# A change to a kernel

A Trainium2 kernel in raw Bass. Each change is traced through the code before it is run; then its result is given, and at the end why.

## The inputs

From the reference program:

~~~python
D_MODEL = 1024
BATCH = 1
SEQ = 512
DEPTH = 2
CHUNK = 64
N_MIXERS = 4
RMS_EPS = 1e-6
A_HEADS = 16
A_HEAD_DIM = D_MODEL // A_HEADS
A_WIDTH = A_HEADS * A_HEAD_DIM
A_LEFT_CHUNKS = 8
A_BAND = (A_LEFT_CHUNKS + 1) * CHUNK
A_MAX_REL = 256
A_REL_SIZE = (CHUNK - 1) + A_MAX_REL + 1
SG_FF = 6 * D_MODEL
SG_HALF = SG_FF // 2
SG_GROUPS = 8
SG_WINDOW = 128
GLA_HEADS = 4
GLA_KEY_WIDTH = D_MODEL // 2
GLA_VALUE_WIDTH = D_MODEL
GLA_DK = GLA_KEY_WIDTH // GLA_HEADS
GLA_DV = GLA_VALUE_WIDTH // GLA_HEADS
GLA_GATE_RANK = 16
GLA_TAU = 16.0
GLA_IN_WIDTH = 2 * GLA_KEY_WIDTH + 2 * GLA_VALUE_WIDTH + GLA_GATE_RANK
SB_HEADS = 16
SB_HEAD_DIM = D_MODEL // SB_HEADS
SB_WIDTH = SB_HEADS * SB_HEAD_DIM
SB_BLOCK = 128
FFN_HIDDEN = 4 * D_MODEL
DEPTH_2 = 1
ATTN_WIDTH = 512
N_HEADS = 8
HEAD_DIM = 64
N_KV_GROUPS = 2
HEADS_PER_GROUP = N_HEADS // N_KV_GROUPS
KV_WIDTH = N_KV_GROUPS * HEAD_DIM
CMP_LEN = 32
CMP_STRIDE = 16
CMP_HIDDEN = 256
SEL_BLOCK = 64
SEL_TOPN = 16
def setup_inputs(seed=0):
    out = dict(first_inputs(seed))
    for name, value in second_inputs(seed + 1).items():
        if name != "x":
            out[name + "_2"] = value
    return out
def setup_inputs(seed=0):
    import zlib
    import numpy as np
    out = dict(_drawn_inputs(seed))
    spreads = {}
    factors = {'norm_mix': 3.529,
     'a_q_gain': 8.0,
     'a_k_gain': 8.0,
     'a_rel_bias': 3.118,
     'b_v_gain': 6.637,
     'b_b_s': 5.618,
     'b_ada_2': 8.0,
     'norm_g_2': 8.0,
     'q_norm_g_2': 8.0,
     'k_cmp_norm_g_2': 21.679,
     'k_slc_norm_g_2': 8.0,
     'k_win_norm_g_2': 8.0,
     'cmp_pos_k_2': 8.0,
     'cmp_pos_v_2': 8.0,
     'cmp_w1_k_2': 6.278,
     'cmp_w2_k_2': 6.613,
     'ssm_a_re_2': 64.0,
     'ssm_a_im_2': 64.0,
     'ssm_log_dt_2': 64.0,
     'ssm_b_re_2': 64.0,
     'ssm_b_im_2': 64.0,
     'ssm_c_re_2': 64.0,
     'ssm_c_im_2': 64.0,
     'glu_w_2': 3.521,
     'glu_b_2': 200.0}
    for name, (base, spread) in spreads.items():
        noise = np.random.default_rng([zlib.crc32(name.encode()), seed]).standard_normal(out[name].shape)
        drawn = base * np.exp(spread * noise) if base else spread * noise
        out[name] = __import__('jax').numpy.asarray(drawn.astype(out[name].dtype))
    for name, factor in factors.items():
        out[name] = (out[name] * factor).astype(out[name].dtype)
    return out
~~~

## The kernel

This version passes the check below. Parts that the changes do not touch are left out, as marked.

~~~python
import concourse.bass as bass
from concourse import mybir
from concourse.alu_op_type import AluOpType as ALU
from contextlib import ExitStack
import math
F32 = mybir.dt.float32
F32R = mybir.dt.float32r
ACT = mybir.ActivationFunctionType
AX = mybir.AxisListType
P = 128
T = 512
D = 1024
KT = D // P
TT = T // P
HT = T // 2
SLAB = 2048
BIG = 1e30
EPS = 1e-6
# ... lines 19 to 42 left out
PRODUCTS = 7
PAIR_BANKS = 10, 6
S_PAIRS = S_BV + 2 * BV_PLAIN
# ... lines 46 to 49 left out
ADA_TILES = 48
# ... lines 51 to 63 left out
G_ALL, CH, ST, L = 32, 16, 64, 8
NCH = T // L
GB = 8
NBLK = G_ALL // GB
# ... lines 68 to 75 stand in the diff
        sems = {}
        def sem(name):
            if name not in sems:
                sems[name] = ctx.enter_context(nc.semaphore(name))
            return sems[name]
# ... lines 81 to 107 left out
        ones = seq("ones", [P, P])
        eps = seq("eps", [P, 1])
# ... lines 110 to 179 left out
        h_qn = at("h_qn", 48 * K, [P, TT, 512])
        h_sq = at("h_sq", 56 * K, [P, TT, 512])
        h_qr = at("h_qr", 56 * K, [P, TT, 512])
        h_kn = at("h_kn", 64 * K, [P, TT, 256])
        h_kr = at("h_kr", 68 * K, [P, TT, 256])
# ... lines 185 to 217 left out
        U = at("U", placed[0], [NCH, GB, L * CH])
# ... lines 219 to 237 left out
        dsk = seq("dsk", [P, 2, CH])
# ... lines 239 to 251 left out
        s5_t = at("s5_t0", 125 * K, [P, TAB_W]), at("s5_t1", 16 * K, [P, TAB_W])
        Tz = at("Tz0", 125 * K + 4 * TAB_W, [P, GB, L * CH]), at("Tz1", 16 * K + 4 * TAB_W, [P, GB, L * CH])
        UT = at("UT", 80 * K, [P, G_ALL, NCH])
# ... lines 255 to 258 left out
        wst = at("wst", 88 * K, [P, GB, NCH])
# ... lines 260 to 272 left out
            def add(self, name, n=1):
                self.at[name] = self.at.get(name, 0) + n
                return self(name)
            def base(self, name):
                return self.at.get(name, 0)
# ... lines 278 to 286 left out
        def ps_of(c):
            return ps[c.base("bank") % 8]
        def wait(eng, name, value):
            if not isinstance(value, int) or value > 0:
                eng.wait_ge(sem(name), value)
        A_WALK = [("p", 0), ("p", 1), ("x", 0), ("p", 2), ("x", 1), ("p", 3), ("x", 2), ("v", 0)]
        UNITS_A = [(h + par, it) for h in range(0, A_HEADS, 2) for it in range(TT) for par in range(2)]
        UNITS_H = [(i, it, br, g) for i in range(4) for it in range(TT) for br in (1, 2) for g in range(H_GROUPS)]
        NUA, NUH = len(UNITS_A), len(UNITS_H)
# ... lines 296 to 309 left out
        U_STEPS = {step: (n // 3, n % 3) for n, step in enumerate((8, 16, 18, 20, 27, 29, 38, 40, 49, 51, 58, 60))}
# ... lines 311 to 318 stand in the diff
        ZA_READ = len(SIDE_A.starts) + 1 + H_USES.index(SIDE_H.starts[1]) + 1
# ... lines 320 to 322 left out
        def _(sp):
# ... lines 324 to 339 left out
            for pair in range(BV_PAIRS):
                b11, b21, b12, b22 = PAIR_BUFS[pair]
                first, slab = S_PAIRS + PRODUCTS * pair, S_PAIRS + 4 * pair
                def load(name, buf, slab):
                    sp.dma_start(st_raw[buf], I["slabs"][slab]).then_inc(sem(LOADS[pair][name][0]), 16)
                if pair == 0:
                    load("12", b12, slab + 2)
                    load("22", b22, slab + 3)
                    sp.wait_ge(sem("lo_done"), first - 1)
                    load("11", b11, slab)
                    sp.wait_ge(sem("lo_done"), first)
                    load("21", b21, slab + 1)
                else:
                    sp.wait_ge(sem("lo_done"), first - PRODUCTS + 4)
                    load("11", b11, slab)
                    sp.wait_ge(sem("lo_done"), first - PRODUCTS + 5)
                    load("12", b12, slab + 2)
                    sp.wait_ge(sem("lo_done"), first - PRODUCTS + 6)
                    load("22", b22, slab + 3)
                    sp.wait_ge(sem("lo_done"), first - PRODUCTS + 7)
                    load("21", b21, slab + 1)
                sp.wait_ge(sem("lo_done"), first + 3)
# ... lines 362 to 367 left out
            for n, slab in enumerate(H_SLABS):
# ... lines 369 to 371 left out
                else:
                    first, half = slab
                    sp.dma_start(w_raw[:, n % 2, :].rearrange("p (s c) -> p s c", s=2),
                                 I["slabs"][S_HQ + first:S_HQ + first + 2, :, D * half:D * half + D].rearrange("s p c -> p s c"))\
# ... lines 376 to 379 left out
            sp.wait_ge(sem("stored"), 16 * KT)
# ... lines 381 to 388 stand in the diff
                        gp.wait_ge(sem("ada_used"), k - 1)
                    gp.dma_start(ada_raw[:, k % 2, :], I["ada"][k]).then_inc(sem(f"ada_in{k % 2}"), 16)
            gp.wait_ge(sem("pair_in7"), 32)
            gp.dma_start(cond[:, 1, :], I["c"][1:2, :].to_broadcast([P, D])).then_inc(sem("c_in1"), 16)
            ada(ADA_FIRST, 16 + ADA_QKV)
            gp.wait_ge(sem("xp_full"), 12)
            for h in range(A_HEADS):
                if h >= 4:
                    gp.wait_ge(sem("s_done"), 2 * TT * (h // 2 - 1))
                gp.dma_start(a_bias[:, h % 4, :], I["a_bias"][h]).then_inc(sem(f"bias_in{h % 4}"), 16)
# ... lines 399 to 401 left out
            def s5_tables(layer):
                first = 48 if layer == 0 else 2 * ADA_TILES
# ... lines 404 to 406 left out
                for b in range(2):
                    blk, k = 2 * layer + b, first + 2 * b * per
                    if blk % 2:
                        gp.wait_ge(sem("tab_done"), blk)
                    mine = slice(0, 3 * GB), slice(3 * GB, 3 * GB + 4 * GB * CH)
                    for q in range(2):
                        for f, cols in zip((3, 4), mine):
                            n = (cols.stop - cols.start) // (2 * f)
                            fields = lambda a: a[:, cols].rearrange("p (f g) -> p f g", f=f)
# ... lines 416 to 423 stand in the diff
                    gp.wait_ge(sem("ktp_done"), blk + 1)
                    for g in range(GB):
                        row = KTp[32 * (g // 2):32 * (g // 2) + CH, g % 2, 0:L * CH]
                        gp.dma_start(tz_d[blk][:, g, :].rearrange("(j c) m -> c j m", c=CH), bass.AP(row.tensor, row.offset, [row.ap[0], [CH, L], [1, L * CH]]))\
                          .then_inc(sem("s5_stored"), 16)
                    ada(k + per + early + 2, k + per + middle + 2)
                    gp.wait_ge(sem("tab_done"), blk + 1)
                    gp.dma_start(tab_d[blk], s5_tab[:]).then_inc(sem("s5_stored"), 16)
                    ada(k + per + middle + 2, k + 2 * per + (0 if b else 2))
            gp.wait_ge(sem("slab_used"), S_FFN0)
            s5_tables(0)
            gp.wait_ge(sem("lo_done"), S_PAIRS + PRODUCTS * (BV_PAIRS - 1) + 5)
            gp.wait_ge(sem("s5_stored"), 16 * (L + 1) * 2)
            gp.dma_start(b_ws[:], I["b_ws"]).then_inc(sem("bws_in"), 16)
            gp.dma_start(b_bs[:], I["b_bs"][0:1].to_broadcast([P, SG_GROUPS, P])).then_inc(sem("bws_in"), 16)
            gp.wait_ge(sem("lo_done"), S_PAIRS + PRODUCTS * (BV_PAIRS - 1) + 6)
            ada(64, 2 * ADA_TILES)
            gp.wait_ge(sem("slab_used"), S_FFN1 + EXTRA)
            s5_tables(1)
            gp.wait_ge(sem("ada_used"), N_ADA)
            gp.wait_ge(sem("s5_stored"), 16 * (L + 1) * NBLK)
            small = [("h_cmask", h_cmask), ("h_flag", h_flag), ("cos", cos), ("sin", sin), ("qg_b", qg_b), ("kg_b", kg_b),
                     ("wg", wg), ("posT", posT), ("w2c", w2c), ("kcg_b", kcg_b), ("h_mask", h_mask), ("glu_b", glu_b)]
            for name, tile in small:
                gp.dma_start(tile[:], I[name]).then_inc(sem("h_in"), 16)
            for b in range(NBLK):
                if b == 0:
                    gp.wait_ge(sem("side_free"), H_READ)
                elif b == 1:
# ... lines 453 to 460 stand in the diff
            mm = nc.tensor.matmul
            def bank(full=False):
                wait(pe, "acc_free", c("bank", -7))
                b = ps_of(c)
                c.add("bank")
                return b
            def three(o, w, x, start, stop, weights_move=False, resumed=False):
                for n, (a, b) in enumerate(((0, 0), (0, 1), (1, 0))):
                    l, r = (x[a], w[b]) if weights_move else (w[a], x[b])
                    last = mm(o, l, r, start=start and n == 0, stop=stop and n == 2, skip_group_check=resumed)
                return last
            def slab_t(x, nk=KT, tiles=2, ready=None, first=True, final=True, after=None, banks=None, n=T, begun=None):
                s = c.base("slab") % 2
                wait(pe, "lo_done", c("slab", 1))
# ... lines 475 to 491 left out
            def panel_natural(between=None):
                bs = [bank() for _ in range(TT)]
                for half in range(2):
                    s = c.base("slab") % 2
                    wait(pe, "lo_done", c("slab", 1))
# ... lines 497 to 509 left out
            def panel_pair(pair):
                b0 = c.base("bank")
                y, z, x = ([ps[(b0 + 2 * j + t) % 8] for t in range(2)] for j in range(3))
                def product(n, to, left, before):
                    s = c.base("slab") % 2
                    wait(pe, "lo_done", c("slab", 1))
                    first = n in (0, 1, 3)
# ... lines 517 to 530 left out
                def y_free(t):
                    pe.wait_ge(sem("acc_free"), b0 - 7 + t)
# ... lines 533 to 688 left out
            def side(plan, s, pair):
                for burst in range(plan.bursts):
# ... lines 691 to 694 left out
                    if burst == 0:
                        if plan.slab(s):
                            wait(pe, "lo_done", c("slab", 1))
                        wait(pe, "side_free", base[0])
# ... lines 699 to 749 left out
            def first_panel():
                bs = [bank() for _ in range(TT)]
                for k in range(KT):
                    s = k // 4
                    if k % 4 == 0:
                        wait(pe, "lo_done", s + 1)
# ... lines 756 to 760 left out
                        if k == KT - 1 and t < TT - 1:
                            last.then_inc(sem("acc_full"), 1)
# ... lines 763 to 769 stand in the diff
                pe.wait_ge(sem("qn_done"), TT * (p + 1))
                for b in range(4):
                    transposes([a_qn[:, p % 2, t, b * P:(b + 1) * P] for t in range(TT)], "xp_full")
            for kind, p in A_WALK:
                if kind == "p" and p == 0:
                    first_panel()
                elif kind == "p":
                    panel_natural()
                elif kind == "v":
# ... lines 779 to 794 left out
            def first_out(k):
                sl = c.base("slab") % 2
                if k == 0:
                    pe.wait_ge(sem("s_done"), NUA)
                    wait(pe, "lo_done", c("slab", 1))
# ... lines 800 to 842 left out
            slab_t(H)
# ... lines 844 to 851 stand in the diff
                for half in range(2):
                    s = c.base("slab") % 2
                    wait(pe, "lo_done", c("slab", 1))
# ... lines 855 to 860 left out
                    if (kind, half) == (0, 0):
                        for i in range(4):
                            transposes([h_qn[:, t, i * P:(i + 1) * P] for t in range(TT)], "hx_full")
                        for i in range(2):
                            transposes([h_kr[:, t, i * P:(i + 1) * P] for t in range(TT)], "hx_full")
                    if (kind, half) == (1, 0):
                        for i in range(4):
# ... lines 868 to 874 stand in the diff
            pe.wait_ge(sem("acc_free"), c("bank"))
            wait(pe, "side_free", base[0])
            base[0] += 1
            for kind in range(2):
                for g in range(H_GROUPS):
                    for m in range(2):
                        col = (kind * 2 + g) * HD
                        last = mm(ps[7][0:CMP_PAD, col:col + HD], hdn[:, kind, m, g * CMP_PAD:(g + 1) * CMP_PAD], w2c[:, kind, m, :],
# ... lines 883 to 887 left out
            def turn_u(b, part):
                pe.wait_ge(sem("side_free"), base[0])
                base[0] += 1
                if part < 2:
                    src = [uT[:, b, :].rearrange("p (n j) -> p j n", j=L)[:, 4 * part + 3 - j, :] for j in range(4)]
                else:
                    src = [U[:, g, :] for g in range(8)]
# ... lines 895 to 912 left out
            def compressed_out(i):
                pe.wait_ge(sem("side_free"), C_COPIED[i])
                for it in range(TT):
# ... lines 916 to 928 stand in the diff
                    i, it, br, _ = UNITS_H[s]
                    n, ts = P * (it + 1), slice(it * P, (it + 1) * P)
                    if s >= 2:
                        pe.wait_ge(sem("hs_done"), s - 1)
                    for g in range(H_GROUPS):
                        r = slice(HD * g, HD * g + HD)
                        last = mm(ps[(s + g) % 3][:, 0:n], hqr[r, i, ts], hk[r, br - 1, 0:n], start=True, stop=True)
# ... lines 936 to 946 left out
                if u >= 0 and s % 2 == 0:
# ... lines 948 to 951 left out
                    for j in range(it + 1):
                        for g in range(H_GROUPS):
                            vc = slice((br - 1) * P + g * HD, (br - 1) * P + (g + 1) * HD)
                            last = mm(ps[5 + i % 2][HD * g:HD * g + HD, it * P:(it + 1) * P], hv[:, j, vc],
                                      h_pt[:, (u + g) % 3, j * P:(j + 1) * P], start=it == 0 and br == 1 and j == 0, stop=False, skip_group_check=True)
# ... lines 957 to 965 stand in the diff
                    pe.wait_ge(sem("side_free"), base[0])
# ... lines 967 to 972 left out
                    compressed(*CMP_STEPS[s])
# ... lines 974 to 979 stand in the diff
                for j in range(4):
                    cols = slice(j * P, (j + 1) * P)
                    for q, g, o in halves:
                        mm(o[:, cols], UT[:, blk * GB + g + j, :], Tz[blk % 2][:, g + j, :], start=True, stop=False)
                    for q, g, o in halves:
                        mm(o[:, cols], v_a[:, g + j, :], t["Hc"][:, g + j, CH:], start=False, stop=False)
                    for q, g, o in halves:
                        last = mm(o[:, cols], v_b[:, g + j, :], t["Hs"][:, g + j, CH:], start=False, stop=True)
# ... lines 988 to 991 left out
            def attention_part(o):
                if o % 4 == 0:
                    wait(pe, "lo_done", c("slab", 1))
# ... lines 995 to 1002 left out
            def turn_y(pair):
# ... lines 1004 to 1025 stand in the diff
            attention_part(7)
            turn_y(1)
            wait(pe, "lo_done", c("slab", 1))
# ... lines 1029 to 1039 left out
            for slot in range(2):
                wait(pe, "lo_done", c("slab", 1))
# ... lines 1042 to 1055 left out
        def _(act):
            c = Count()
            A = nc.scalar.activation
            def split():
# ... lines 1060 to 1064 left out
                wait(act, "slab_used", c("split", -1))
                A(w_hi[s][:], w_raw[:, s, :], ACT.Copy).then_inc(sem("hi_done"), 1)
                c.add("split")
                c.add("raw")
            def split_product(pair, n):
# ... lines 1070 to 1080 left out
                A(w_hi[s][:], raw, ACT.Copy).then_inc(sem("hi_done"), 1)
                c.add("split")
            def high_sum(i, n):
                act.wait_ge(sem("st_sums"), n)
                A(sum_hi[:, i, :, :].rearrange("p k t -> p (k t)"), sum_raw(i), ACT.Copy).then_inc(sem("sum_hi"), 1)
            def panel_pair(pair):
# ... lines 1087 to 1095 left out
                def keep(n, t, bank, to):
                    filled(n, t)
                    A(to, bank[t][:], ACT.Copy).then_inc(sem("st_kept"), 1)
# ... lines 1099 to 1154 left out
                c.add("bank", tiles)
# ... lines 1156 to 1176 left out
            def square(o, half):
# ... lines 1178 to 1180 left out
                if o == 0:
                    to = acc[:]
                elif o == KT - 1:
                    to = sq7[:, ts]
                else:
                    wait(act, "nacc", 9 * (c.base("tails") - 1) + i - 2)
                    to = sq_x[:, i % 2, 0:T if half is None else HT]
                A(to, xT[:, o, ts], ACT.Square).then_inc(sem("nsq"), 1)
# ... lines 1189 to 1211 left out
            def root(half):
# ... lines 1213 to 1215 left out
                A(stat[:, 2 * half:2 * half + 2], b[:, 0:2], ACT.Sqrt, bias=eps[:], scale=1.0 / D).then_inc(sem("nstd"), 1)
# ... lines 1217 to 1231 left out
            def side(plan, s, place):
# ... lines 1233 to 1235 left out
                if u is not None:
# ... lines 1237 to 1242 left out
                    A(o, ps[7][:, 0:o.shape[-1]], ACT.Copy).then_inc(sem("side_free"), 1)
            def u_copy(b, part):
                act.wait_ge(sem("u_full"), 3 * b + part + 1)
                if part < 2:
                    o = U[:, :, 64 * (1 - part):64 * (1 - part) + 64].rearrange("n g (j c) -> n j g c", c=CH)
                    A(o, ps[7][0:NCH, :].rearrange("n (j g c) -> n j g c", j=4, g=8), ACT.Copy).then_inc(sem("side_free"), 1)
                else:
                    pair, q = b // 2, b % 2
                    o = UT[:, 2 * GB * pair:2 * GB * (pair + 1), :].rearrange("p (b q j) n -> p b q j n", b=2, q=2)[:, :, q, :, :]
                    A(o, ps[7][:].rearrange("p (b j n) -> p b j n", b=2, n=NCH), ACT.Copy).then_inc(sem("side_free"), 1)
            def attention_a(place):
                for s in range(8 * (KT - 1) + 16):
                    side(SIDE_A, s, place)
                    u = s - 6
                    if 0 <= u < NUA:
# ... lines 1258 to 1261 left out
                        A(a_pt[:, u % 4, 0:n], ps[3 + u % 2][:, 0:n], ACT.Copy).then_inc(sem("pt_ready"), 1)
# ... lines 1263 to 1269 left out
                    if s in A_KEPT:
                        i = A_KEPT.index(s)
                        act.wait_ge(sem("o_kept"), i + 1)
                        A(h_hi[:, i, :], a_oT[:, i, :], ACT.Copy).then_inc(sem("xo_hi"), 1)
                    i = (s - 15) // 8
                    if s % 8 == 7 and i >= A_EARLY:
                        act.wait_ge(sem("o_full"), 4 * i + 4)
                        A(h_hi[:, i, :], ps[5 + i % 2][:], ACT.Copy).then_inc(sem("xo_hi"), 1)
            def s5_stage(s):
# ... lines 1279 to 1281 left out
                elif s == 1:
                    act.wait_ge(sem("ang_done"), c("blk", 1))
                    wait(act, "s5_stored", c("blk") * (16 * (L + 1)))
                    A(par["r1"][:], par["xr"][:], ACT.Exp).then_inc(sem("trig_done"), 1)
                    A(tab["r8"], par["xr"][:], ACT.Exp, scale=float(L)).then_inc(sem("trig_done"), 1)
                    A(par["sn"][:], par["th"][:], ACT.Sin).then_inc(sem("trig_done"), 1)
                    A(par["h2"][:], par["th"][:], ACT.Sin, scale=0.5).then_inc(sem("trig_done"), 1)
                elif s == 6:
                    for q in range(4):
# ... lines 1291 to 1299 stand in the diff
                elif s == 15:
# ... lines 1301 to 1338 left out
            def high_half(g, behind):
                ts = slice(HT * (g // 4), HT * (g // 4) + HT)
                act.wait_ge(sem("acc_free"), c("bank", -behind))
                A(hid_hi[:, g % 4, ts], relu2[:, g % 2, 0:HT], ACT.Copy).then_inc(sem("hid_hi_done"), 1)
            def high(g, behind):
                act.wait_ge(sem("acc_free"), c("bank", -behind))
                A(hid_hi[:, g, :], relu2[:, g % 2, :], ACT.Copy).then_inc(sem("hid_hi_done"), 1)
# ... lines 1346 to 1351 left out
            for k in range(KT):
                act.wait_ge(sem(f"x_in{k // 2}"), 16)
                if k >= 3:
# ... lines 1355 to 1361 stand in the diff
            A(stat[:, 0:TT], ps_of(c)[:, 0:TT], ACT.Sqrt, bias=eps[:], scale=1.0 / D).then_inc(sem("nstd0"), 1)
# ... lines 1363 to 1368 left out
            for kind, p in A_WALK:
                if kind == "p":
                    def square_a(t, b):
                        wait(act, "red_done", p)
# ... lines 1373 to 1376 left out
                    A(rstd[:], stat[:], ACT.Sqrt, bias=eps[:], scale=1.0 / HD).then_inc(sem("std_done"), 1)
# ... lines 1378 to 1411 left out
            A(stat[:, 0:TT], stat[:, 0:TT], ACT.Sqrt, bias=eps[:], scale=1.0 / SG_HALF).then_inc(sem("std_done"), 1)
            for ch in range(CHUNKS):
                for s in range(4):
                    split()
                    for m in range(2):
                        b = full(m)
                        wait(act, "acc_free", c("bank", -1))
# ... lines 1419 to 1421 left out
                        A(g_hi[:, 2 * s + m, :], b_vm[:], ACT.Copy).then_inc(sem("g_hi_done"), 1)
# ... lines 1423 to 1433 left out
            act.wait_ge(sem("red_done"), 6)
# ... lines 1435 to 1441 stand in the diff
            act.wait_ge(sem("red_done"), 7)
            A(rstd[:, 0:16], stat[:, 0:16], ACT.Sqrt, bias=eps[:], scale=1.0 / HD).then_inc(sem("std_done"), 1)
# ... lines 1444 to 1450 left out
            for kind in range(2):
                for _ in range(2):
                    split()
# ... lines 1454 to 1466 stand in the diff
                    u_copy(*U_STEPS[s - 1])
                if s - 1 in CMP_STEPS and CMP_STEPS[s - 1][1] == 1:
# ... lines 1469 to 1472 left out
                    A(c_pt[i % 2][:].rearrange("p a b -> p (a b)"), ps[7][:, 0:256], ACT.Copy).then_inc(sem("side_free"), 1)
# ... lines 1474 to 1476 left out
                if s in ZA_STEPS:
# ... lines 1478 to 1481 left out
                    A(z_t[:], za[:, i, :], ACT.Tanh, scale=0.5).then_inc(sem("za_tanh"), 1)
                u = s - 6
                if 0 <= u < NUH:
# ... lines 1485 to 1488 left out
                    A(h_pt[:, u % 3, 0:n], ps[3 + u % 2][:, 0:n], ACT.Copy).then_inc(sem("hpt_ready"), 1)
                if s < NUH:
                    n = P * (UNITS_H[s][1] + 1)
                    act.wait_ge(sem("hs_done"), s + 1)
                    if s >= 8:
# ... lines 1494 to 1499 stand in the diff
                    i = OUT_STEPS[s - 3]
                    act.wait_ge(sem("hxo_gated"), i + 1)
                    A(o_hi[:, i, :], h_gate[:], ACT.Copy).then_inc(sem("hxo_hi"), 1)
            act.wait_ge(sem("side_free"), SIDE_ALL)
            A(zs[:], zs[:], ACT.Silu).then_inc(sem("zs_done"), 1)
            def high_y(pair):
                act.wait_ge(sem("yt_done"), 2 * (pair + 1))
                for ct in (2 * pair, 2 * pair + 1):
                    A(y_hi[:, ct, :], yT[:, ct, :], ACT.Copy).then_inc(sem("y_hi_done"), 1)
            def gelu_y(blk):
# ... lines 1510 to 1531 stand in the diff
                b = full(m, 4)
                if m >= 2:
# ... lines 1534 to 1536 left out
                A(h_hi[:, 4 + m, :], mx_t[:, m % 2, :], ACT.Copy).then_inc(sem("mix_hi"), 1)
# ... lines 1538 to 1540 left out
        def _(dve):
# ... lines 1542 to 1544 left out
            def step(ins, *more):
                for i in (ins, *more):
                    i.then_inc(sem("dve_step"), 1)
                    c.add("step")
                dve.wait_ge(sem("dve_step"), c("step"))
# ... lines 1550 to 1662 left out
            def free(ins, n=1):
                ins.then_inc(sem("acc_free"), n)
# ... lines 1665 to 1675 left out
            def ada_put():
                n, first = c.base("ada") - ada_base[0], c("ada", ada_base[0] - c.base("ada"))
# ... lines 1678 to 1898 left out
            def g_rows():
                step(tt(four(t_a, L), taps(bbo[:, 0:GB, :], L), power(Lr, L), ALU.mult), tt(four(t_b, L), taps(bbx[:], L), power(Ls, L), ALU.mult))
                tt(Gb[:], t_a[:, :, 0:L * CH], t_b[:, :, 0:L * CH], ALU.add).then_inc(sem("gb_done"), 1)
                dve.wait_ge(sem("gb_done"), c("blk", 1))
            def h_cos():
                step(tt(four(t_a, TAPS), taps(s5_i["Co"], TAPS), power(Lr1, TAPS), ALU.mult))
                step(tt(four(t_b, TAPS), taps(s5_i["Cx"], TAPS), power(Ls1, TAPS), ALU.mult))
                tt(tab["Hc"], t_a[:], t_b[:], ALU.add).then_inc(sem("hc_done"), 1)
                dve.wait_ge(sem("hc_done"), c("blk", 1))
            def g_free():
                dve.wait_ge(sem("gt_done"), c("blk") * 4 + 4)
                free(V.engine_nop(), 4)
                c.add("bank", 4)
            def k_rows():
                step(V.memset(KTp[:, :, 0:ZPAD], 0.0))
                for g in range(2):
                    dve.wait_ge(sem("kt_full"), c("blk") * 2 + (g + 1))
                    src = ps_of(c)
# ... lines 1917 to 1920 left out
                V.engine_nop().then_inc(sem("ktp_done"), 1)
            def h_sin():
                step(tt(four(t_a, TAPS), taps(s5_i["Co"], TAPS), power(Ls, TAPS), ALU.mult))
                step(tt(four(t_b, TAPS), taps(s5_i["Cx"], TAPS), power(Lr, TAPS), ALU.mult))
                tt(tab["Hs"], t_a[:], t_b[:], ALU.subtract).then_inc(sem("tab_done"), 1)
                dve.wait_ge(sem("tab_done"), c("blk", 1))
            def chunk_angles(*sizes):
                Er, Ei, q_r, q_i = tab["Er"], tab["Ei"], p_["er"], p_["ei"]
                for n in sizes:
                    if n == 1:
                        wait(dve, "s5_stored", c("blk") * (16 * (L + 1)))
# ... lines 1932 to 1986 left out
            for k in range(1, KT):
                dve.wait_ge(sem("nsq0"), k + 1)
                wait(dve, "nacc0", k - 1)
                tt(acc[:], acc[:], sq_x[:, k % 2, :], ALU.add).then_inc(sem("nacc0"), 1)
            for i in range(KT // 2):
# ... lines 1992 to 1998 stand in the diff
            first_pair(1)
# ... lines 2000 to 2186 left out
            for t in range(TT):
                free(tt(h_qn[:, t, :].rearrange("p (h d) -> p h d", d=HD), banks[t][:].rearrange("p (h d) -> p h d", d=HD),
                        stat[:, 8 * t:8 * t + 8].unsqueeze(2).to_broadcast([P, 8, HD]), ALU.mult))
            freed()
            split()
            c.add("slab")
# ... lines 2193 to 2199 stand in the diff
                co = cos[:].unsqueeze(2).to_broadcast([P, TT, heads, 32])
                si = sin[:].unsqueeze(2).to_broadcast([P, TT, heads, 32])
                a, b = h_t1[:, :, 0:heads, :], h_t2[:, :, 0:heads, :]
# ... lines 2203 to 2211 stand in the diff
            natural_end(lambda t, b: banks.setdefault(t, b))
            dve.wait_ge(sem("sq_done"), SQUARES + 2 * TT)
# ... lines 2214 to 2217 left out
            for t in range(TT):
                step(tt(h_kn[:, t, :].rearrange("p (h d) -> p h d", d=HD), banks[t][:, 0:256].rearrange("p (h d) -> p h d", d=HD),
                        stat[:, 4 * t:4 * t + 4].unsqueeze(2).to_broadcast([P, 4, HD]), ALU.mult))
# ... lines 2221 to 2227 stand in the diff
            step(cp(gT[:], b[0:24, :]))
            V.engine_nop().then_inc(sem("gT_copied"), 1)
            free(V.engine_nop())
            def half(tile, k, between=lambda: None, begun=False):
                if not begun:
                    split()
                for m in range(2):
                    b = full(m)
                    free(cp(tile[:, 2 * k + m, :], b[:]))
# ... lines 2237 to 2239 left out
            def blocks(kind):
                ins = []
                src = crT[:, kind, :].rearrange("p (n l) -> p l n", l=16)
# ... lines 2243 to 2251 left out
            def split_blocks(kind):
                step(cp(bl_hi[:], bl[:]))
                tt(bl_lo[:], bl[:], bl_hi[:].bitcast(F32), ALU.subtract).then_inc(sem("bl_done"), 1)
                dve.wait_ge(sem("bl_done"), kind + 1)
# ... lines 2256 to 2260 left out
            V.engine_nop().then_inc(sem("gates_copied"), 1)
# ... lines 2262 to 2276 left out
            for kind in range(2):
# ... lines 2278 to 2281 left out
                if kind == 0:
# ... lines 2283 to 2285 left out
                for i in range(2, 6) if kind == 0 else range(6, 10):
                    turned_x(i)
                dve.wait_ge(sem("slab_used"), c("slab", 1))
# ... lines 2289 to 2295 stand in the diff
                def turned():
                    dve.wait_ge(sem("hT_turned"), kind + 1)
# ... lines 2298 to 2304 stand in the diff
            step(cp(kcn[:], kc[:, 0, :, :]), *[cp(vblk[CMP_PAD * r:CMP_PAD * (r + 1), r // 2, HD * (r % 2):HD * (r % 2) + HD], kc[:, 1, r % 2, :]) for r in range(4)])
            V.engine_nop().then_inc(sem("side_free"), 1)
            step(tt(kcsq[:], kcn[:], kcn[:], ALU.mult))
            V.tensor_reduce(kst[:, 0:2], kcsq[:], AX.X, ALU.add).then_inc(sem("kc_red"), 1)
# ... lines 2309 to 2323 stand in the diff
                if blk:
                    dve.wait_ge(sem("y_mm"), blk)
                step(tt(v_a[:, :, 1:], wst[:, :, 0:NCH - 1], t["Er"][:, :, 0:NCH - 1], ALU.mult))
                tt(v_b[:, :, 1:], wst[:, :, 0:NCH - 1], t["Ei"][:, :, 0:NCH - 1], ALU.mult).then_inc(sem("st_done"), 1)
            for s in range(NUH + 11):
                if s < NUH:
# ... lines 2330 to 2344 left out
                if s == KCT_STEP + 1:
# ... lines 2346 to 2348 left out
                    V.engine_nop().then_inc(sem("side_free"), 1)
                if s - 1 in CMP_STEPS and CMP_STEPS[s - 1][1] == 0 or s in CMP_SCALE:
# ... lines 2351 to 2353 left out
                    if part == 0:
# ... lines 2355 to 2360 left out
                        V.engine_nop().then_inc(sem("side_free"), 1)
# ... lines 2362 to 2398 left out
            def y_free(blk, n=1):
                dve.wait_ge(sem("yn_gelu"), blk + 1)
                free(V.engine_nop(), n)
                c.add("bank", n)
# ... lines 2403 to 2407 left out
            def turned_y(pair):
                o = yT[:, 2 * pair:2 * pair + 2, :].rearrange("p q (n i) -> p i q n", i=L)
                for half in range(2):
                    dve.wait_ge(sem("yt_full"), 2 * pair + half + 1)
                    cp(o[:, 4 * half:4 * half + 4, :, :], ps_of(c)[:].rearrange("p (i q n) -> p i q n", i=4, q=2)).then_inc(sem("yt_done"), 1)
                    dve.wait_ge(sem("yt_done"), 2 * pair + half + 1)
                    free(V.engine_nop())
# ... lines 2415 to 2418 left out
            def gate_y(ct):
# ... lines 2420 to 2426 stand in the diff
            attention_part(2)
            y_free(1)
# ... lines 2429 to 2467 left out
def kernel(**inputs):
# ... lines 2469 to 2491 left out
    heads = lambda m, n: m.reshape(m.shape[0], 8, n)[:, order].reshape(m.shape[0], 8 * n)
# ... lines 2493 to 2505 left out
    A = {"slabs": slabs, "ada": np.concatenate([ada(a["ada_w"][0]), ada(a["ada_w"][1]), ada(a["w_ada_2"][0])]),
         "xT": a["x"][0].T.reshape(KT, 128, T).transpose(1, 0, 2), "ident": np.eye(128),
         "norm_g": np.stack([col(a["norm_mix"][0]), col(a["norm_ffn"][0]), col(a["norm_mix"][1]), col(a["norm_ffn"][1]),
                             col(a["norm_g_2"][0])], 1),
         "mod_b": np.concatenate([col(a["ada_b"][0]), col(a["ada_b"][1]), col(a["b_ada_2"][0])], 1),
         "aqk_g": np.stack([np.tile(a["a_q_gain"][0], 2), np.tile(a["a_k_gain"][0], 2)], 1),
# ... lines 2512 to 2545 left out
    dsk = np.zeros((CH, G_ALL, CH), np.float32)
# ... lines 2547 to 2549 left out
    arrays, I = {}, {}
# ... lines 2551 to 2553 left out
        I[name] = nc.dram_tensor(f"in_{name}", v.shape, F32, kind="ExternalInput").ap()
    out = nc.dram_tensor("out_x", (128, KT, T), F32, kind="ExternalOutput").ap()
    tab_d = nc.dram_tensor("s5_tables", (NBLK, 128, TAB_W), F32, kind="Internal").ap()
    tz_d = nc.dram_tensor("s5_toeplitz", (NBLK, 128, GB, L * CH), F32, kind="Internal").ap()
# ... lines 2558 to 2561 left out
~~~

## The check

Each version is built for the chip and then run in the instruction-level simulator with its race detector on. The run must end, and the outputs must be finite and agree with the reference within bounds. A version can fail by a data race, a semaphore race, a deadlock, NaN or inf, wrong values, a read of memory that it has not written, or a refusal by the build. The simulator fills memory that was never written with NaN and refuses most reads of bytes that still belong to an earlier tile.

## Change 1, to the kernel above

~~~diff
--- before.py
+++ after.py
@@ -68,8 +68,9 @@
 TAPS = L + 1
 ZPAD = (L - 1) * CH
 S5_IN = 3 * GB + 4 * GB * CH + 2
-TAB = dict(Hc=GB * TAPS * CH, Hs=GB * TAPS * CH, Gt=GB * 2 * P, Er=GB * NCH, Ei=GB * NCH, r8=GB)
+TAB = dict(Hc=GB * TAPS * CH, Hs=GB * TAPS * CH, Gt=GB * P, Er=GB * NCH, Ei=GB * NCH, r8=GB)
 TAB_W = sum(TAB.values())
+TAB_OUT = TAB["Hc"] + TAB["Hs"]
 def program(nc, I, out, tab_d, tz_d):
     ctx = ExitStack()
     with ctx:
@@ -311,8 +312,7 @@
         CMP_STEPS = {step: (n // 2, n % 2) for n, step in enumerate((6, 14, 25, 31, 36, 42, 47, 53))}
         CMP_SCALE = {step + 4: i for step, (i, part) in CMP_STEPS.items() if part == 0}
         OUT_STEPS = {16 * i + 22: i for i in range(4)}
-        STATES_0 = {NUH + 3: 0, NUH + 5: 1}
-        RECURRENCE_0 = NUH + 6
+        STATES_0, SWAP_0, RECURRENCE_0 = NUH + 1, NUH + 3, NUH + 3
         ZA_STEPS = {16 * i + SIDE_H.starts[1] + 3: i for i in range(4)}
         H_USES = sorted([*SIDE_H.starts, KCT_STEP, *U_STEPS, *CMP_STEPS])
         H_READ = len(SIDE_A.starts) + 1 + H_USES.index(SIDE_H.starts[-1]) + 1
@@ -381,8 +381,8 @@
         @block.gpsimd
         def _(gp):
             gp.dma_start(cond[:, 0, :], I["c"][0:1, :].to_broadcast([P, D])).then_inc(sem("c_in0"), 16)
-            gp.memset(ones[:], 1.0).then_inc(sem("ones_set"), 1)
-            gp.memset(eps[:], EPS).then_inc(sem("ones_set"), 1)
+            gp.memset(ones[:], 1.0).then_inc(sem("gp_set"), 1)
+            gp.memset(eps[:], EPS).then_inc(sem("gp_set"), 1)
             def ada(k0, k1):
                 for k in range(k0, k1):
                     if k >= ADA_FIRST + 2:
@@ -416,8 +416,8 @@
                             gp.dma_start(fields(s5_in)[:, :, n * q:n * (q + 1)], fields(I["s5_in"][2 * layer + q])[:, :, n * b:n * (b + 1)])\
                               .then_inc(sem("s5_in"), 16)
                     gp.dma_start(s5_in[:, mine[1].stop:], I["s5_in"][blk][:, mine[1].stop:]).then_inc(sem("s5_in"), 16)
-                    gp.memset(dsk[:], 0.0).then_inc(sem("dsk_zero"), 1)
-                    gp.wait_ge(sem("dsk_zero"), blk + 1)
+                    gp.memset(dsk[:], 0.0).then_inc(sem("gp_set"), 1)
+                    gp.wait_ge(sem("gp_set"), blk + 3)
                     for q in range(4):
                         gp.dma_start(dsk[32 * q:32 * q + CH, :, :], I["dsk"][2 * layer + q // 2][:, 4 * b + 2 * (q % 2):4 * b + 2 * (q % 2) + 2, :]).then_inc(sem("s5_in"), 16)
                     ada(k + (2 if b else 0), k + per + early + 2)
@@ -453,8 +453,9 @@
                     gp.wait_ge(sem("hs_done"), NUH)
                 else:
                     gp.wait_ge(sem("y_mm"), b - 1)
-                gp.dma_start(s5_t[b % 2][:], tab_d[b]).then_inc(sem(f"tab_in{b % 2}"), 16)
-                gp.dma_start(Tz[b % 2][:], tz_d[b]).then_inc(sem(f"tab_in{b % 2}"), 16)
+                gp.dma_start(s5_t[b % 2][:, TAB_OUT:], tab_d[b][:, TAB_OUT:]).then_inc(sem(f"tab_in{b % 2}"), 16)
+                gp.dma_start(s5_t[b % 2][:, 0:TAB_OUT], tab_d[b][:, 0:TAB_OUT]).then_inc(sem(f"out_in{b % 2}"), 16)
+                gp.dma_start(Tz[b % 2][:], tz_d[b]).then_inc(sem(f"out_in{b % 2}"), 16)
         @block.tensor
         def _(pe):
             c = Count()
@@ -763,7 +764,7 @@
                     if k % 4 == 3:
                         last.then_inc(sem("slab_used"), 1)
                 c.add("slab", 2)
-            pe.wait_ge(sem("ones_set"), 2)
+            pe.wait_ge(sem("gp_set"), 2)
             pe.wait_ge(sem("consts_in"), 80)
             first_norm()
             def turn_x(p):
@@ -844,8 +845,7 @@
             pe.wait_ge(sem("gT_copied"), 1)
             transposes([gT[:, t * P:(t + 1) * P] for t in range(TT)], "gates_turned")
             slab_t(H)
-            pe.wait_ge(sem("hq_done"), 1)
-            pe.wait_ge(sem("hk_done"), 1)
+            pe.wait_ge(sem("rope_done"), 2)
             for kind in range(2):
                 pe.wait_ge(sem("bl_done"), kind + 1)
                 b = bank()
@@ -868,7 +868,7 @@
                             transposes([h_qr[:, t, i * P:(i + 1) * P] for t in range(TT)], "hx_full")
                 def turn(m, kind=kind):
                     if m == 0:
-                        pe.wait_ge(sem("hT_copied"), kind + 1)
+                        pe.wait_ge(sem("hidden_copied"), 2 * kind + 1)
                         transposes([hT[:, kind, j * P:(j + 1) * P] for j in range(2)], "hT_turned")
                 slab_t(H, after=turn)
             pe.wait_ge(sem("hdn_done"), 2)
@@ -916,13 +916,12 @@
                     last = mm(ps[5 + i % 2][:, it * P:(it + 1) * P], vblk[:, it % 2, :], c_pt[i % 2][:, it // 2, :],
                               start=False, stop=True, skip_group_check=True)
                 last.then_inc(sem("c_out"), 1)
-            def states(blk, q):
+            def states(blk):
                 t = tables(s5_t[blk % 2])
-                if q == 0:
-                    pe.wait_ge(sem(f"tab_in{blk % 2}"), 32 * (blk // 2 + 1))
+                pe.wait_ge(sem(f"tab_in{blk % 2}"), 16 * (blk // 2 + 1))
                 b = bank()
                 for g in range(GB):
-                    last = mm(b[:, g * NCH:(g + 1) * NCH], t["Gt"][:, g, q * P:(q + 1) * P], UT[:, blk * GB + g, :], start=True, stop=True)
+                    last = mm(b[:, g * NCH:(g + 1) * NCH], t["Gt"][:, g, :], UT[:, blk * GB + g, :], start=True, stop=True)
                 last.then_inc(sem("x_full"), 1)
             for s in range(NUH + 7):
                 if s < NUH and s % 2 == 0:
@@ -957,9 +956,9 @@
                     last.then_inc(sem("ho_full"), 1)
                 if s in OUT_STEPS:
                     compressed_out(OUT_STEPS[s])
-                if s in STATES_0:
+                if s == STATES_0:
                     pe.wait_ge(sem("hs_done"), NUH)
-                    states(0, STATES_0[s])
+                    states(0)
                 side(SIDE_H, s, pair_h)
                 if s == KCT_STEP:
                     pe.wait_ge(sem("kcn_done"), 1)
@@ -974,6 +973,7 @@
             pe.wait_ge(sem("side_free"), base[0])
             def outputs(blk):
                 t = tables(s5_t[blk % 2])
+                pe.wait_ge(sem(f"out_in{blk % 2}"), 32 * (blk // 2 + 1))
                 pe.wait_ge(sem("st_done"), blk + 1)
                 b = bank()
                 halves = [(q, 4 * q, b[q * NCH:(q + 1) * NCH, :]) for q in range(2)]
@@ -1004,22 +1004,19 @@
                 pe.wait_ge(sem("yn_gelu"), 2 * (pair + 1))
                 for half in range(2):
                     transposes([y_nat[pair][:, i, :] for i in range(4 * half, 4 * half + 4)], "yt_full")
-            def next_states(blk):
-                for q in range(2):
-                    states(blk, q)
             outputs(0)
-            c.add("bank", 4)
+            c.add("bank", 5)
             attention_part(0)
-            next_states(1)
+            states(1)
             attention_part(1)
             attention_part(2)
             outputs(1)
-            next_states(2)
+            states(2)
             turn_y(0)
             attention_part(3)
             attention_part(4)
             outputs(2)
-            next_states(3)
+            states(3)
             attention_part(5)
             attention_part(6)
             outputs(3)
@@ -1291,9 +1288,7 @@
                         act.wait_ge(sem("gb_full"), c("blk") * 4 + (q + 1))
                         src = ps_of(c)[:, 0:2 * P].rearrange("p (g m) -> p g m", m=P)
                         o = tab["Gt"][:, 2 * q:2 * q + 2, :]
-                        A(o[:, :, 0:P], src, ACT.Copy)
-                        A(o[:, :, P:P + ST], src[:, :, ST:P], ACT.Copy)
-                        A(o[:, :, P + ST:2 * P], src[:, :, 0:ST], ACT.Copy, scale=-1.0).then_inc(sem("gt_done"), 1)
+                        A(o, src, ACT.Copy).then_inc(sem("gt_done"), 1)
                         c.add("bank")
                 elif s == 9:
                     c.add("bank", 2)
@@ -1355,7 +1350,7 @@
                     act.wait_ge(sem("nacc0"), k - 2)
                 A(sq_x[:, k % 2, :] if k else acc[:], xT[:, k, :], ACT.Square).then_inc(sem("nsq0"), 1)
             silu(0)
-            act.wait_ge(sem("ones_set"), 2)
+            act.wait_ge(sem("gp_set"), 2)
             A(stat[:, 8:9], eps[:], ACT.Sqrt)
             act.wait_ge(sem("consts_in"), 80)
             act.wait_ge(sem("nsum0"), 1)
@@ -1435,7 +1430,7 @@
             A(rstd[:], stat[:], ACT.Sqrt, bias=eps[:], scale=1.0 / HD).then_inc(sem("std_done"), 1)
             split()
             c.add("slab")
-            act.wait_ge(sem("hq_done"), 1)
+            act.wait_ge(sem("rope_done"), 1)
             def square_k(t, b):
                 A(h_t1[:, t, :, :], b[:, 0:256].rearrange("p (a b) -> p a b", b=32), ACT.Square).then_inc(sem("sq_done"), 1)
             natural_end(square_k)
@@ -1454,13 +1449,19 @@
                     c.add("slab")
                 c.add("bank", 2)
                 skip_t()
-                act.wait_ge(sem("hdn_copied"), kind + 1)
+                act.wait_ge(sem("hidden_copied"), 2 * kind + 2)
                 A(hdn[:, kind, :, :], hdn[:, kind, :, :], ACT.Gelu_apprx_tanh).then_inc(sem("hdn_done"), 1)
             split()
             act.wait_ge(sem("kc_red"), 1)
             A(kst[:, 0:2], kst[:, 0:2], ACT.Sqrt, bias=eps[0:CMP_PAD, :], scale=1.0 / HD).then_inc(sem("kc_std"), 1)
             def place_z(u):
                 return za[:, 2 + u, :] if u < 2 else zs[:, u - 2, :]
+            def swap(blk):
+                act.wait_ge(sem("x_full"), blk + 1)
+                wait(act, "st_done", blk)
+                x, w = ps_of(c), wst[:].rearrange("p g n -> p (g n)")
+                A(w[0:ST, :], x[ST:P, :], ACT.Copy).then_inc(sem("x_swapped"), 1)
+                A(w[ST:P, :], x[0:ST, :], ACT.Copy, scale=-1.0).then_inc(sem("x_swapped"), 1)
             for s in range(NUH + 10):
                 side(SIDE_H, s, place_z)
                 if s - 1 in U_STEPS:
@@ -1494,6 +1495,8 @@
                         act.wait_ge(sem("hp_ready"), s - 7)
                     A(h_p[:, s % 8, 0:n], h_p[:, s % 8, 0:n], ACT.Exp, bias=neg_max[:, s % 8:s % 8 + 1], scale=-1.0,
                       accum_out=row_sum[:, s % 8:s % 8 + 1]).then_inc(sem("he_done"), 1)
+                if s == SWAP_0:
+                    swap(0)
                 if s == NUH + 8:
                     split()
                 if s - 3 in OUT_STEPS:
@@ -1510,22 +1513,29 @@
                 act.wait_ge(sem("y_mm"), blk + 1)
                 o = y_nat[blk // 2][:, :, NCH * (blk % 2):NCH * (blk % 2) + NCH].rearrange("p i (g c) -> p g i c", c=CH)
                 A(o, ps_of(c)[:].rearrange("p (g i c) -> p g i c", g=4, i=L), ACT.Gelu_apprx_tanh).then_inc(sem("yn_gelu"), 1)
-            OUT_BANK = 2, 12, 19, 24
             first = c.base("bank")
-            c.add("bank", OUT_BANK[0])
+            def to(n):
+                c.add("bank", first + n - c.base("bank"))
+            to(1)
             gelu_y(0)
-            c.add("bank", OUT_BANK[1] - OUT_BANK[0])
+            to(8)
+            swap(1)
+            to(11)
             gelu_y(1)
+            to(12)
+            swap(2)
             split()
             high_y(0)
-            c.add("bank", OUT_BANK[2] - OUT_BANK[1])
+            to(17)
             gelu_y(2)
-            c.add("bank", OUT_BANK[3] - OUT_BANK[2])
+            to(18)
+            swap(3)
+            to(21)
             gelu_y(3)
             split()
             high_y(1)
-            c.add("bank", 28 - OUT_BANK[3])
-            assert first % 8 == 0 and c.base("bank") == first + 28
+            to(25)
+            assert first % 8 == 0
             c.add("full", 6)
             c.add("slab", 2)
             for m in range(4):
@@ -1992,7 +2002,7 @@
                 dve.wait_ge(sem(f"x_in{i}"), 16)
             dve.wait_ge(sem("cond_done"), 1)
             dve.wait_ge(sem("consts_in"), 80)
-            dve.wait_ge(sem("ones_set"), 2)
+            dve.wait_ge(sem("gp_set"), 2)
             first_pair(0)
             dve.wait_ge(sem("nstd0"), 1)
             free(V.reciprocal(rstd[:, 0:TT], stat[:, 0:TT]))
@@ -2193,7 +2203,7 @@
             dve.wait_ge(sem("h_in"), 16 * N_SMALL)
             step(*[tt(h_qn[:, t, :].rearrange("p (h d) -> p h d", d=HD), h_qn[:, t, :].rearrange("p (h d) -> p h d", d=HD),
                       qg_b[:].unsqueeze(1).to_broadcast([P, 8, HD]), ALU.mult) for t in range(TT)])
-            def rope(src, dst, heads, signal):
+            def rope(src, dst, heads, n):
                 x = src[:].rearrange("p t (h d) -> p t h d", d=HD)
                 o = dst[:].rearrange("p t (h d) -> p t h d", d=HD)
                 x1, x2, o1, o2 = x[:, :, :, 0:32], x[:, :, :, 32:HD], o[:, :, :, 0:32], o[:, :, :, 32:HD]
@@ -2203,9 +2213,9 @@
                 step(tt(a, x1, co, ALU.mult), tt(b, x2, si, ALU.mult))
                 step(tt(o1, a, b, ALU.subtract))
                 step(tt(a, x2, co, ALU.mult), tt(b, x1, si, ALU.mult))
-                tt(o2, a, b, ALU.add).then_inc(sem(signal), 1)
-                dve.wait_ge(sem(signal), 1)
-            rope(h_qn, h_qr, 8, "hq_done")
+                tt(o2, a, b, ALU.add).then_inc(sem("rope_done"), 1)
+                dve.wait_ge(sem("rope_done"), n)
+            rope(h_qn, h_qr, 8, 1)
             step(cp(wg_hi[:], wg[:]))
             tt(wg_lo[:], wg[:], wg_hi[:].bitcast(F32), ALU.subtract).then_inc(sem("wg_split"), 1)
             banks = {}
@@ -2221,7 +2231,7 @@
                 free(cp(hv[:, t, :], banks[t][:, 256:512]))
             step(*[tt(h_kn[:, t, :].rearrange("p (h d) -> p h d", d=HD), h_kn[:, t, :].rearrange("p (h d) -> p h d", d=HD),
                       kg_b[:], ALU.mult) for t in range(TT)])
-            rope(h_kn, h_kr, 4, "hk_done")
+            rope(h_kn, h_kr, 4, 2)
             dve.wait_ge(sem("gates_full"), 1)
             b = ps_of(c)
             c.add("bank")
@@ -2289,7 +2299,7 @@
                 free(cp(hT[:, kind, :], hidden[0:2 * CMP_PAD, 0:256]))
                 c.add("slab")
                 freed()
-                V.engine_nop().then_inc(sem("hT_copied"), 1)
+                V.engine_nop().then_inc(sem("hidden_copied"), 1)
                 if kind == 0:
                     blocks(1)
                     split_blocks(1)
@@ -2298,7 +2308,7 @@
                     free(cp(hdn[:, kind, :, :], ps_of(c)[:, 0:4 * CMP_PAD].rearrange("p (m n) -> p m n", m=2)))
                     c.add("bank")
                     freed()
-                    V.engine_nop().then_inc(sem("hdn_copied"), 1)
+                    V.engine_nop().then_inc(sem("hidden_copied"), 1)
                 half(uT if kind == 0 else za, 1 - kind, turned)
             dve.wait_ge(sem("kc_full"), 1)
             kc = ps[7][0:CMP_PAD, :].rearrange("n (k g d) -> n k g d", k=4, d=HD)
@@ -2309,15 +2319,14 @@
             dve.wait_ge(sem("gts_done"), 1)
             def recurrence(blk):
                 t = tables(s5_t[blk % 2])
-                dve.wait_ge(sem(f"tab_in{blk % 2}"), 32 * (blk // 2 + 1))
+                dve.wait_ge(sem(f"tab_in{blk % 2}"), 16 * (blk // 2 + 1))
                 va, vb = v_c[:], wst[:]
-                dve.wait_ge(sem("x_full"), 2 * blk + 1)
+                dve.wait_ge(sem("x_full"), blk + 1)
                 step(tt(va, ps_of(c)[:].rearrange("p (g n) -> p g n", n=NCH), t["Er"], ALU.mult))
+                dve.wait_ge(sem("x_swapped"), 2 * (blk + 1))
+                step(tt(vb, vb, t["Ei"], ALU.mult))
+                free(tt(va, va, vb, ALU.add))
                 c.add("bank")
-                dve.wait_ge(sem("x_full"), 2 * blk + 2)
-                step(tt(vb, ps_of(c)[:].rearrange("p (g n) -> p g n", n=NCH), t["Ei"], ALU.mult))
-                c.add("bank")
-                free(tt(va, va, vb, ALU.add), 2)
                 freed()
                 step(*[V.tensor_tensor_scan(wst[:, g, :], t["r8"][:, g:g + 1].to_broadcast([P, NCH]), v_c[:, g, :],
                                             0.0, ALU.mult, ALU.add) for g in range(GB)])
@@ -2420,7 +2429,7 @@
                 dve.wait_ge(sem("zs_done"), 1)
                 tt(zs[:, ct, :], zs[:, ct, :], yT[:, ct, :], ALU.mult).then_inc(sem("yz_done"), 1)
             split()
-            y_free(0, 5)
+            y_free(0, 6)
             attention_part(0)
             recurrence(1)
             attention_part(1)
~~~

### Trace

1. Hunks in diff order.
 - `TAB`: `Gt` goes from `GB*2*P` to `GB*P`; new `TAB_OUT = Hc + Hs`.
 - Step constants: `STATES_0`, `SWAP_0`, `RECURRENCE_0` become NUH+1, NUH+3, NUH+3.
 - `ones_set` and `dsk_zero` merge into `gp_set`.
 - Table load splits into `tab_in` (one DMA) and `out_in` (two DMAs).
 - `hq_done`/`hk_done` become `rope_done`; `hT_copied`/`hdn_copied` become `hidden_copied`.
 - `states` fills one bank per block; `outputs` waits on `out_in`; the skip is 5 banks.
 - ACT: one `Gt` copy instead of three; new `swap` reads the state bank and writes `wst`, incrementing `x_swapped`; bank positions through `to(n)`.
 - DVE: `recurrence` reads one bank plus `wst`; `y_free(0, 6)`.

2. `gp_set`. Two start-up memsets give 2. The block memsets give 3, 4, 5, 6, and `gp.wait_ge(sem("gp_set"), blk + 3)` asks 3 to 6. All increments come from one engine, and the first block memset follows `gp.wait_ge(sem("slab_used"), S_FFN0)`, so the value-2 waits concern only the first two. Closed.

3. `rope_done`: the q call ends at 1, the k call at 2. ACT asks 1, PE asks 2, and DVE waits on its own `n`. `hidden_copied`: kind 0 gives 1 after `hT`, then 2 after `hdn` in `turned`; kind 1 gives 3 and 4. PE asks `2*kind+1` (1, 3), ACT `2*kind+2` (2, 4). Each `hdn` increment follows `hT_turned`, so no increment is mistaken for the other.

4. Table split. `TAB` is ordered Hc, Hs, Gt, Er, Ei, r8, so `TAB_OUT:` holds what `states` and `recurrence` read, and `0:TAB_OUT` holds what `outputs` reads besides `Tz`. For blk 0 the waits are `tab_in0` 16 and `out_in0` 32; for blk 2 they are 32 and 64. The b=2 load follows `y_mm >= 1`, hence follows `outputs(0)`, which waited for 32 and for `st_done`. The full increment is demanded each time. No stale part can be read.

5. `Gt` build: four q trips write groups 0-1, 2-3, 4-5, 6-7, source and destination [P, 2, P]. The body of `tables` is left out; the dictionary width GB*P fits GB groups of P. The table tiles shrink by 8*128*4 = 4096 bytes, so no space is added.

6. Algebra. The former second half of `Gt` gave rows 0-63 = x[64:128] and rows 64-127 = -x[0:64]. `swap` writes `w[0:ST]` from `x[ST:P]` and `w[ST:P]` from `x[0:ST]` with scale -1. These agree, and GB*NCH = 8*64 = 512 matches one bank. The operands are fp32 PSUM to SBUF on ScalarE, starting at partitions 0 or 64 on each side. Values agree.

7. Banks, relative to `first`, a multiple of 8. PE: states0 0, outputs0 1, skip 2-6, part0 7, states1 8, parts 9 and 10, outputs1 11, states2 12, turn_y 13-14, parts 15 and 16, outputs2 17, states3 18, parts 19 and 20, outputs3 21, part7 22, turn_y 23-24. The end is 25. ACT's `to(1)`, `to(8)`, `to(11)`, `to(12)`, `to(17)`, `to(18)`, `to(21)`, `to(25)` match. DVE frees one in `recurrence(0)`, then `y_free(0, 6)` covers 1-6, and part 0 is 7. The same counting under the old code gives 2, 12, 19, 24, its `OUT_BANK`. `swap(0)` comes before any printed bank add of this phase, so `ps_of(c)` is `ps[0]`, where `states(0)` wrote.

8. Could `wst` be overwritten too early? `wait(act, "st_done", blk)` holds swap(1) until the first recurrence has made both `v_a` and `v_b`; the `v_a` product is inside `step`, ahead of the `st_done` increment. DVE multiplies `wst` only after `x_swapped >= 2*(blk+1)`, which counts both copies. The first tenant of the bytes at 88K before `wst` is not printed. This ordering of `wst` between blocks holds.

9. Could the single state bank be reused too early? PE's next use needs `acc_free`, raised by `free(tt(va, va, vb, ALU.add))`, which follows the `x_swapped` wait. Both readers are finished by then.

10. Deadlock? swap(1) needs `states(1)`, which PE issues after part 0; the slab for part 0 was split before ACT step NUH+8. swap(2) needs `states(2)`, issued ahead of part 4, so ACT's `split()` after swap(2) is reached. `swap(3)` follows `gelu_y(2)` as `states(3)` follows `outputs(2)`. At NUH+3, DVE waits for ACT's swap(0) and ACT for PE step NUH+1. The DVE lag lines of the attention loop are left out, so that startup is not fully checkable; the printed lines show no cycle.

11. Two engines on one PSUM bank. After PE's `x_full`, ACT does `act.wait_ge(sem("x_full"), blk + 1)` and then reads `x[ST:P, :]` and `x[0:ST, :]`. DVE does `dve.wait_ge(sem("x_full"), blk + 1)` and at once `tt(va, ps_of(c)[:]..., t["Er"], ALU.mult)`, all 128 partitions of the same bank. What orders the two? `x_swapped` is waited on only after the DVE read, and ACT waits only on `st_done` of the previous block. Nothing does.

12. Numbers for blk 0: both read `ps[0]` once `x_full` reaches 1. ACT's first copy covers partitions 64-127, its second 0-63; DVE streams 512 columns on all four quadrants. For blk 1 the bank is 8 % 8 = 0 and the freedom is the same; blk 2 uses bank 4, blk 3 bank 2. In the old code DVE alone read both state banks, so the change introduces this pairing.

13. Do two reads count? The Trainium skill's PSUM page says ScalarE and VectorE reading one bank and quadrant at once raises `PSUM_COLLISION`, read against read included, and that colliding readers mostly get wrong data. Its rule is to guard by bank and quadrant. An ordinary overlap check that asks for a write would let two reads through, which leaves doubt about the detector.

14. Weighing. Semaphore merges, DMA split, bank positions and algebra close. The unseen items are the lag at NUH+3 and the earlier tenant of `wst`. The one fault the printed lines establish is the unordered ACT and DVE access to the state bank, first possible at block 0 and repeated in every block. The forecast is a bank conflict, with a pass left open should read pairs not be flagged.

Verdict before the run: it fails with a data race (chance of passing: 45 in 100).

### Result

The version failed with a data race.

~~~text
PsumBankConflict: PSUM bank conflict (core 0): Activation READ(ps0) and the earlier DVE READ(ps0) both use PSUM bank 0, partitions 64-95, and nothing orders them: the earlier instruction is DVE instruction #2310 and engine Activation is only synchronized with DVE instructions through #2302.
Prior Instruction I-16798 : DVE TensorTensor wait:S[x_full]>=1 out=[dt.float32@v_c_208_set:[[512, 128], [1, 512]]] in=[dt.float32@ps0_set:[[512, 128], [1, 512]], dt.float32@s5_t0_199_set+3328:[[4360, 128], [1, 512]]] op=AluOpType.mult  update:S[dve_step]++1
Current Instruction I-12711 : ACT Activation wait:S[x_full]>=1 out=[dt.float32@wst_209_set:[[512, 64], [1, 512]]] in=[dt.float32@ps0_set+32768:[[512, 64], [1, 512]], 0, 1, 0] func=ActivationFunctionType.Copy  update:S[x_swapped]++1
~~~

## Trying a fix

Step 11 found it: bank 0 is `ps0`, DVE #2310 is the `t["Er"]` product, I-12711 is `swap(0)`'s first copy, and #2302 precedes #2310. The repair must separate the two readers; moving the existing `x_swapped` wait ahead of the product does so in every block.

~~~diff
--- before.py
+++ after.py
@@ -2323,6 +2323,6 @@
                 va, vb = v_c[:], wst[:]
                 dve.wait_ge(sem("x_full"), blk + 1)
+                dve.wait_ge(sem("x_swapped"), 2 * (blk + 1))
                 step(tt(va, ps_of(c)[:].rearrange("p (g n) -> p g n", n=NCH), t["Er"], ALU.mult))
-                dve.wait_ge(sem("x_swapped"), 2 * (blk + 1))
                 step(tt(vb, vb, t["Ei"], ALU.mult))
                 free(tt(va, va, vb, ALU.add))
~~~

DVE now touches the state bank only after both copies of `swap` have finished, and `acc_free` still follows both readers. No count, bank or byte changes. The wait only moves across a product whose `dve_step` signal no printed ACT line awaits, so no new cycle is visible. The remaining risk is a hidden fault: an earlier tenant of `wst`, or a left-out line in the startup at NUH+3. A pass is likely. Chance of passing: 86 in 100.

The patched version passed the check.

The pass confirms the cause and that the printed order suffices; the patched version was not run on a chip. The patch cures the fault. It gives up the overlap of the two ACT copies with DVE's first product, and that overlap was the fault. DVE's `x_full` wait stays, though `x_swapped` already implies it. No other printed place needs the mend, and no other hunk was tested alone.

## Why change 1 failed

The rule is that two engines may not use one bank and quadrant at once, even when both only read. It comes from the Trainium skill's PSUM page. Before change 1, DVE alone read the state banks, and `acc_free` ordered PE's next write behind it. By the same page a chip would be harmed too (not run): colliding reads raise `PSUM_COLLISION` and mostly return wrong data.

The trace in hindsight. Steps 11 and 12 decided it, and both hold. Step 13's doubt, that a check "that asks for a write would let two reads through", is settled: the detector flags two reads. Step 10's start-up and the earlier tenant of `wst` in step 8 rested on left-out lines; the patched version keeps the same handover, and its run reported no fault there.

To carry over. When a change gives a second engine an access to a PSUM bank and quadrant, find the wait that orders it with the first engine's access: a shared wait on the producer's semaphore does not, and two reads already conflict.
